# A change to a kernel

A Trainium2 kernel in raw Bass. Each change is traced through the code before it is run; then its result is given, and at the end why.

## The inputs

From the reference program:

~~~python
D_MODEL = 1024
BATCH = 1
SEQ = 512
DEPTH = 1
DEC_BATCH = 8
DEC_SEQ = 4
PAST_LEN = 256
PAGE_SIZE = 128
D_RNN = D_MODEL
RNN_BLOCKS = 16
RNN_BLOCK_W = D_RNN // RNN_BLOCKS
CONV_W = 4
LRU_C = 8.0
N_HEADS = 8
HEAD_DIM = 64
ATT_W = N_HEADS * HEAD_DIM
IDX_HEADS = 8
IDX_DIM = 64
TOPK_MAX = 256
QBLOCK = 128
N_BUCKETS = 32
MAX_DISTANCE = 128
D_FF = ((-(-8 * D_MODEL // 3) + 255) // 256) * 256
P_DIM = 256
EPS = 1e-6
IN_WIDTHS = (D_RNN, D_RNN, ATT_W, ATT_W, ATT_W, IDX_HEADS * IDX_DIM, IDX_DIM, IDX_HEADS, D_MODEL, D_MODEL)
D_IN = sum(IN_WIDTHS)
kernel_name = 'hybrid_rglru_dsa_decoder_step'
~~~

The reference program's inputs, by name, type and shape:

~~~text
x_prompt: float32 [1, 512, 1024]
x_sample: float32 [8, 4, 1024]
p_prompt: float32 [1, 1, 512, 256]
p_sample: float32 [1, 8, 4, 256]
cache_k: float32 [1, 20, 128, 8, 64]
cache_v: float32 [1, 20, 128, 8, 64]
cache_idx_k: float32 [1, 20, 128, 64]
state_rglru_h: float32 [1, 8, 1024]
state_conv: float32 [1, 8, 3, 1024]
page_table: int32 [8, 2]
rel_bias: float32 [32, 8]
norm_mix: float32 [1, 1024]
w_in: float32 [1, 1024, 6216]
conv_w: float32 [1, 4, 1024]
conv_b: float32 [1, 1024]
w_rg_a: float32 [1, 16, 64, 64]
b_rg_a: float32 [1, 1024]
w_rg_x: float32 [1, 16, 64, 64]
b_rg_x: float32 [1, 1024]
lru_lambda: float32 [1, 1024]
w_rnn_out: float32 [1, 1024, 1024]
w_att_out: float32 [1, 512, 1024]
w_o: float32 [1, 1024, 1024]
norm_ffn: float32 [1, 1024]
w_ffn_gate: float32 [1, 1024, 2816]
w_ffn_up: float32 [1, 1024, 2816]
w_ffn_down: float32 [1, 2816, 1024]
norm_ple: float32 [1, 1024]
w_ple_gate: float32 [1, 1024, 1024]
w_ple_proj: float32 [1, 256, 1024]
norm_final: float32 [1024]
~~~

## The kernel

This version passes the check below. Parts that the changes do not touch are left out, as marked.

~~~python
from contextlib import ExitStack
import numpy as np
import concourse.bass as bass
from concourse import mybir
F32 = mybir.dt.float32
F32R = mybir.dt.float32r
I32 = mybir.dt.int32
ALU = mybir.AluOpType
ACT = mybir.ActivationFunctionType
P = 128
D = 1024
DC = D // P
SEQ = 512
NB = 8
NJ = 4
NS = NB * NJ
# ... lines 17 to 20 left out
HD = 64
ATT = NH * HD
HP = NH // 2
PG = 128
# ... lines 25 to 42 left out
RING = 4
UC = 8
CW = 4
EXT = CW - 1 + SEQ + NB * (CW - 1 + NJ)
EO = EXT - (CW - 1)
EH = EO // 2
# ... lines 49 to 52 left out
R_MIX, R_FFN, R_PLE, R_FIN, R_CW, R_CB, R_BA, R_BX, R_LAM, R_SC, R_SH = 0, 1, 2, 3, 4, 8, 9, 10, 11, 12, 36
NR = 44
C_CP, C_CS, C_HP, C_HS, NC = 0, 3, 27, 28, 36
W_AT = dict(xr=0, gr=D, q=2 * D, k=2 * D + ATT, v=2 * D + 2 * ATT, iq=2 * D + 3 * ATT,
            ik=2 * D + 4 * ATT, ga=2 * D + 4 * ATT + HD + NH, gb=3 * D + 4 * ATT + HD + NH)
def plan_tiles():
# ... lines 59 to 62 left out
    tiles = [w_in("iq", j) for j in range(HP)] + [w_in("ik", 0, HD + NH)]
    for kind in ("q", "k", "v"):
        tiles += [w_in(kind, j) for j in range(HP)]
    tiles.append(w_in("xr", 0))
    for c in range(DC):
        tiles += [w_in("xr", c + 1)] * (c + 1 < DC) + [w_in("gr", c)]
    for j in range(DC):
        tiles += [w_in("ga", j), square("rnn", j, "w_rnn_out", "y")]
# ... lines 71 to 75 left out
    for f0, fn in FFN_HALVES:
        for f in range(f0, f0 + fn):
            tiles += [square("gate", f, "w_ffn_gate", "h"), square("up", f, "w_ffn_up", "h")]
# ... lines 79 to 105 left out
def plan_aux():
# ... lines 107 to 115 left out
    for c in range(DC):
        jobs += [("gate", c, 0, 0), ("gate", c, 0, 1), ("gate", c, 1, 0), ("gate", c, 1, 1)]
# ... lines 118 to 136 left out
def hybrid_decoder_step(nc, a, o):
# ... lines 138 to 140 left out
    def place(name, shape, dt=F32, over=None, plus=0):
        size = 4 * int(np.prod(shape[1:]))
        if over is None:
            spot[name] = free[0]
            free[0] += (size + 31) // 32 * 32
        else:
            spot[name] = spot[over] + plus
        assert spot[name] + size <= 229344, (name, spot[name] + size - 229344)
        return nc.alloc_sbuf_tensor_at(name, shape, dt, offset=spot[name])
    wraw = place("wraw", [P, RING, UC, P])
    whi = place("whi", [P, RING, UC, P], F32R)
    wlo = place("wlo", [P, RING, UC, P], F32R)
# ... lines 153 to 161 left out
    ikw = place("ikw", [P, T])
    ik2 = place("ik2", [P, T])
    score = [None] + [place(f"score{i}", [P, P * (i + 1)]) for i in range(1, TT)]
    score_s = place("score_s", [NS, SK + 8])
    mask0 = place("mask0", [P, P])
    ident = place("ident", [P, P])
    ones = place("ones", [P, P])
    prmT = place("prmT", [P, DC, NR])
    iwtok = place("iwtok", [P, TT + 1, NH])
    vtok_s = place("vtok_s", [NS, ATT])
# ... lines 172 to 177 stand in the diff
    tail = place("tail", [P, 1144])
    nbuf = hmul + [place(f"nbuf{i}", [P, T], F32, "tail", 4 * T * i) for i in range(2)]
    xtok = place("xtok", [P, TT + 1, D], F32, "act_hi")
    lines = place("lines", [NH, LW], F32, "act_hi", 22656)
    idxp = place("idxp", [P, NB * NPG, 2, HD], F32, "act_lo")
    iks = place("iks", [P, NB, PAST], F32, "act_lo", 8192)
    prm = place("prm", [NR, D], F32, "act_lo", 17408)
    onehot = place("onehot", [NBUCK, LW], F32, "act_lo", 21504)
    relb = place("relb", [NBUCK, NH], F32, "act_lo", 24064)
# ... lines 187 to 195 left out
    iktok = place("iktok", [P, TT + 1, HD + NH], F32, "act_hi", 7936)
# ... lines 197 to 209 left out
    bd = place("bd", [P, DC, 2, P], F32, "iqT")
    line = 4 * (EXT + 5)
    xe = [place(f"xe{i}", [P, EXT], F32, "x", line * i) for i in range(2)]
    xc = [place(f"xc{i}", [P, EO], F32, "x", line * (2 + i)) for i in range(2)]
    rq = [place("rq0", [P, EO], F32, "x", line * 4), place("rq1", [P, EO], F32, "act_lo", 22016)]
    ig = [place("ig0", [P, EO], F32, "x", line * 5), place("ig1", [P, EO], F32, "ikw", 1184)]
    sq = [place("sq0", [P, EO], F32, "x", line * 6), place("sq1", [P, EO], F32, "tail", 2304)]
    dec = [place("dec0", [P, EO], F32, "act_hi", 11040), place("dec1", [P, EO], F32, "act_lo", 15232)]
    stO = place("stO", [P, DC, NC], F32, "x", line * 7)
    hs = place("hs", [P, EO], F32, "tail")
# ... lines 220 to 240 left out
    with ctx:
# ... lines 242 to 245 left out
        w_loaded = sems("w_loaded", RING)
        w_hi, w_lo, w_used = sem("w_hi"), sem("w_lo"), sem("w_used")
# ... lines 248 to 250 left out
        small_in, bd_in, bias_in = sem("small_in"), sem("bd_in"), sem("bias_in")
# ... lines 252 to 267 left out
        lru_a, lru_v, bd_zero, xe_ok, tap0 = sem("lru_a"), sem("lru_v"), sem("bd_zero"), sem("xe_ok"), sem("tap0")
        xc_ok, q_lru, sqrt_ok, u_ok, hs_ok = sem("xc_ok"), sem("q_lru"), sem("sqrt_ok"), sem("u_ok"), sem("hs_ok")
# ... lines 270 to 286 left out
        def bank(job):
            return psX[AUX[job] % 2]
        y_order = [(t, 0) for t in range(TT)] + [(t, 1) for t in range(TT)] + [(TT, 0), (TT, 1)]
        y_pairs = [psD[:, 2 * (t % 2) + k, :] for t in (len(TILES) - 2, len(TILES) - 1) for k in range(2)]
        y_bank = [psX[2], psX[3], *y_pairs, psX[1 - AUX[("ss", 3)] % 2], bank(("ss", 3)), psX[2], psX[3]]
# ... lines 292 to 296 left out
        def chunk(tensor, c):
            return tensor[:, c, :] if isinstance(c, int) else tensor[:, bass.ds(c, 1), :].rearrange("p o t -> p (o t)")
        def got_tile(eng, t, it=0):
            eng.wait_ge(w_used, LAST_UNIT[t] + 1 + 4 * it)
        def got_job(eng, job):
            eng.wait_ge(aux_done, AUX[job] + 1)
        def read_job(ins, job):
            return ins.then_inc(aux_read[AUX[job] % 2], 1)
# ... lines 305 to 321 left out
                eng.wait_ge(xn_ok, c + 1)
        U = {k: FIRST[(k, 0)] for k in ("iq", "ik", "q", "k", "v", "xr", "ga", "gb", "wo", "pp", "pg")}
        U["pp2"] = FIRST[("pp", DC // 2)]
        h_last = (0, U["wo"], FIRST[("down", 0, True)])
        start_order = (TT, 0, 1, 2, 3)
        def columns(t):
            return (P * t, P * (t + 1)) if t < TT else (SEQ, T)
        def turned(job, tensor):
            _, t, k = job
# ... lines 331 to 336 stand in the diff
            def load(n, it=0):
                _, _, (w, r0, rc, c0, cc, _, _) = UNITS[n]
                if n >= RING:
                    sp.wait_ge(w_lo, n - RING + 1 + 4 * it)
                columns = slice(c0, c0 + cc) if isinstance(it, int) else bass.ds(c0 + 2 * P * it, cc)
                src = a[w][0, P * r0:P * (r0 + rc), columns].rearrange("(c p) n -> p c n", p=P)
                sp.dma_start(wraw[:, n % RING, 0:rc, 0:cc], src).then_inc(w_loaded[n % RING], 16)
            def pages(dst, pool, b, got):
                for g in range(NPG):
                    page = sp.value_load(pt[0:1, NPG * b + g:NPG * b + g + 1], min_val=0, max_val=n_pool - 1)
                    src = a[pool][0, bass.ds(page, 1)].rearrange("o s h d -> (o s) (h d)")
                    sp.dma_start(dst[:, g, :], src).then_inc(got, 16)
# ... lines 349 to 361 left out
            for n in range(2, RING):
# ... lines 363 to 367 left out
            for b in range(NB):
                for g in range(NPG):
                    page = sp.value_load(pt[0:1, NPG * b + g:NPG * b + g + 1], min_val=0, max_val=n_pool - 1)
                    src = a["cache_idx_k"][0, bass.ds(page, 1)].rearrange("o s d -> (o s) d")
                    sp.dma_start(idxp[:, NPG * b + g], src.unsqueeze(1).broadcast_to([PG, 2, HD])).then_inc(idxp_in, 16)
                if b == NB // 2 - 1:
                    load(RING)
                elif b == NB // 2 + 1:
                    load(RING + 1)
# ... lines 377 to 379 left out
            for n in range(RING + 2, 9):
# ... lines 381 to 385 left out
            sp.dma_start(o["idx_k_prompt"][0, 0].rearrange("(t p) d -> p t d", p=P),
                         iktok[:, 0:TT, 0:HD]).then_inc(out_done, 16)
            sp.dma_start(o["idx_k_sample"][0].rearrange("b j d -> (b j) d"),
                         iktok[0:NS, TT, 0:HD]).then_inc(out_done, 16)
# ... lines 390 to 403 left out
            for g, w in enumerate(("w_rg_a", "w_rg_x")):
                for h in range(2):
                    sp.dma_start(bd[HD * h:HD * (h + 1), :, g, HD * h:HD * (h + 1)],
                                 a[w][0].rearrange("(c h) k d -> h k c d", h=2)[h]).then_inc(bd_in, 16)
            load(16)
            for t in range(TT + 1):
# ... lines 410 to 412 left out
                dst = (o["k_prompt"][0, 0, P * t:P * (t + 1)].rearrange("s h d -> s (h d)") if t < TT
                       else o["k_sample"][0].rearrange("b j h d -> (b j) (h d)"))
                sp.dma_start(dst, ktok[t % 2][0:rows, :]).then_inc(ktok_out[t % 2], 16)
# ... lines 416 to 423 left out
            for t in range(TT + 1):
                job_read(sp, ("vout", t))
                dst = (o["v_prompt"][0, 0, P * t:P * (t + 1)].rearrange("s h d -> s (h d)") if t < TT
                       else o["v_sample"][0].rearrange("b j h d -> (b j) (h d)"))
                sp.dma_start(dst, vtok[:, t, :] if t < TT else vtok_s[:]).then_inc(out_done, 16)
# ... lines 429 to 439 left out
            job_read(sp, ("gate", DC - 1, 1, 1))
# ... lines 441 to 458 left out
            while n < U["gb"] + RING + 1:
# ... lines 460 to 469 left out
            for half, (f0, fn) in enumerate(FFN_HALVES):
                while n < FIRST[("gate", f0)]:
# ... lines 472 to 480 left out
            for t in range(TT + 1):
# ... lines 482 to 484 left out
                dst = (o["y_prompt"][0, P * t:P * (t + 1), :] if t < TT
                       else o["y_sample"].rearrange("b j d -> (b j) d"))
                sp.dma_start(dst, ytok[0:rows, t, :]).then_inc(out_done, 16)
            sp.wait_ge(out_done, 16 * (2 + TT + 1 + 4 + TT + 1))
            sp.wait_ge(ktok_out[0], 16 * 3)
            sp.wait_ge(ktok_out[1], 16 * 2)
            sp.wait_ge(x_saved, 16)
        @block.scalar
        def _(act):
            sc = nc.scalar
            steps = [0]
            def link(ins):
                steps[0] += 1
                ins.then_inc(act_step, 1)
# ... lines 499 to 504 stand in the diff
                if n >= RING:
                    act.wait_ge(w_used, n - RING + 1 + 4 * it)
                sc.copy(whi[:, n % RING, 0:rc, 0:cc], wraw[:, n % RING, 0:rc, 0:cc]).then_inc(w_hi, 1)
            def root(dst, src, signal):
                sc.activation(dst, src, ACT.Sqrt).then_inc(signal, 1)
            def start_square(i):
                t = start_order[i]
                rows = P if t < TT else NS
                act.wait_ge(x_in[t], 16)
                if i:
# ... lines 515 to 522 left out
            def start_hi(t):
                for k in range(2):
                    got_job(act, ("h", t, k))
                    dst, src = turned(("h", t, k), h_hi)
                    sc.copy(dst, src).then_inc(h0_hi, 1)
            def raw_out(t, k):
                got_job(act, ("x", t, k))
                dst, src = turned(("x", t, k), x)
                read_job(sc.copy(dst, src), ("x", t, k))
# ... lines 532 to 553 left out
            got_job(act, "xs")
            read_job(sc.copy(x[:, :, SEQ:T], bank("xs")[:, 0:DC * NS].rearrange("p (c s) -> p c s", s=NS)), "xs")
            round_weights(3)
            def decay_start():
                got_job(act, "prm")
                read_job(sc.copy(prmT[:], bank("prm")[:, 0:DC * NR].rearrange("p (c r) -> p c r", r=NR)), "prm")
                job_read(act, "prm")
                link(sc.activation(lru[:, 0, :], prmT[:, :, R_LAM], ACT.Abs))
                sc.activation(lru[:, 1, :], lru[:, 0, :], ACT.Exp, scale=-1.0).then_inc(lru_a, 1)
            n = 0
            for t in tiles_of("iq"):
                got_tile(act, t)
                read_tile(sc.copy(two(iqT[:, t, :]), acc(t)), t)
                round_weights(n + RING)
# ... lines 568 to 570 left out
                if n == U["ik"]:
                    for k in (0, 2):
                        got_job(act, ("iks", k))
                        dst = iks[:, 2 * k:2 * k + 2, :].rearrange("p b s -> p (b s)")
                        read_job(sc.copy(dst, bank(("iks", k))), ("iks", k))
            t = tiles_of("ik")[0]
            got_tile(act, t)
            link(sc.copy(two(ikw[0:HD + NH, :]), acc(t)[0:HD + NH]))
            sc.copy(two(ik2[0:HD, :]), acc(t)[0:HD])
            read_tile(sc.copy(two(ik2[HD:P, :]), acc(t)[0:HD]), t)
            round_weights(n + RING)
            n += 1
            def index_relu(s):
                got_job(act, ("idx", s))
# ... lines 585 to 587 left out
                read_job(sc.activation(relu[s % 2][:, 0:w], bank(("idx", s))[:, 0:w], ACT.Relu, scale=HD ** -0.5),
                         ("idx", s))
            def key_rows(t):
                rows = P if t < TT else NS
                got_job(act, ("kout", t))
# ... lines 593 to 597 left out
                read_job(sc.copy(ktok[t % 2][0:rows, :], bank(("kout", t))[0:rows, :]), ("kout", t))
            def value_rows(t):
                rows = P if t < TT else NS
                got_job(act, ("vout", t))
                dst = vtok[:, t, :] if t < TT else vtok_s[:]
                read_job(sc.copy(dst, bank(("vout", t))[0:rows, :]), ("vout", t))
            def past_keys(b):
                for g in range(NPG):
                    got_job(act, ("kts", b, g))
                    if b >= 4 and g == 0:
                        act.wait_ge(slogit_q, 1)
                    dst = kts[b % 4][:, :, PG * g:PG * (g + 1)]
                    src = bank(("kts", b, g))[:].rearrange("p (m s) -> p m s", s=PG)
                    read_job(sc.copy(dst, src), ("kts", b, g))
            for kind, dst, scale in (("q", qT, HD ** -0.5), ("k", kT, 1.0), ("v", vT, 1.0)):
                for t in tiles_of(kind):
# ... lines 614 to 629 left out
                    read_tile(sc.activation(two(dst[:, j, :]), acc(t), ACT.Copy, scale=scale), t)
                    round_weights(n + RING)
# ... lines 632 to 636 left out
            def sample_exp(g):
                job_read(act, ("smask", g))
                sc.activation(ps_s[:, g, :], ps_s[:, g, :], ACT.Exp, bias=sstat[:, g:g + 1], scale=-1.0,
                              accum_out=sstat[:, 2 + g:3 + g]).then_inc(sexp_ok, 1)
            def sample_turned():
                got_job(act, "spt")
                read_job(sc.copy(pts[:].rearrange("p a g q -> p (a g q)"), bank("spt")), "spt")
                got_job(act, "spn")
                read_job(sc.copy(ptn[:].rearrange("p g q -> p (g q)"), bank("spn")[0:NS, 0:2 * P]), "spn")
            def sample_out_hi():
                got_job(act, "so")
                sc.copy(act_hi[:, 8:FA, SEQ:T], bank("so")[:, 0:HP * NS].rearrange("p (m t) -> p m t", m=HP))\
                    .then_inc(so_hi, 1)
            def conv_line(c, t):
# ... lines 651 to 658 left out
                sc.copy(seqs(xe[s][:, S0:EXT])[:, :, 0:CW - 1],
                        prmT[:, c, R_SC:R_SH].rearrange("p (b i) -> p b i", b=NB)).then_inc(xe_ok, 1)
                sc.copy(xe[s][:, CW - 1:CW - 1 + HT], ps[:, 0, :]).then_inc(xe_ok, 1)
                sc.copy(xe[s][:, CW - 1 + HT:S0], ps[:, 1, 0:SEQ - HT]).then_inc(xe_ok, 1)
                read_tile(sc.copy(seqs(xe[s][:, S0:EXT])[:, :, CW - 1:ST],
                                  ps[:, 1, SEQ - HT:HT].rearrange("p (b j) -> p b j", j=NJ)), t)
                act.wait_ge(xe_ok, 3 * (c + 1))
                tile_is_read(act, "xr", c)
                sc.activation(xc[s][:], xe[s][:, 0:EO], ACT.Identity, scale=prmT[:, c, R_CW:R_CW + 1],
                              bias=prmT[:, c, R_CB:R_CB + 1]).then_inc(tap0, 1)
            def gates(c, which):
                s = c % 2
                if which:
                    pass
                elif c >= 2:
                    act.wait_ge(hs_ok, c - 1)
                elif c == 0:
                    act.wait_ge(lru_v, 1)
                    job_read(act, ("vout", TT))
# ... lines 678 to 688 stand in the diff
                        if c:
                            act.wait_ge(u_w, c)
                        sc.activation(dec[c // 5][:], rq[s][:], ACT.Exp, scale=lru[:, 6, c:c + 1],
                                      bias=lru[:, 6, c:c + 1]).then_inc(dec_ok, 1)
                        sc.activation(rq[s][:], rq[s][:], ACT.Tanh, scale=lru[:, 3, c:c + 1],
                                      bias=lru[:, 3, c:c + 1]).then_inc(q_lru, 1)
            def gelu_path(c, t):
                got_tile(act, t)
                if c >= 2:
# ... lines 698 to 703 left out
            def initial_states(c):
                act.wait_ge(decay_ok, c + 1)
                sc.copy(seqs(rq[c % 2][:, SEQ:EO])[:, :, CW - 2:CW - 1],
                        prmT[:, c, R_SH:NR].rearrange("p (b i) -> p b i", i=1)).then_inc(h0_ok, 1)
            def final_states(c):
                act.wait_ge(hs_ok, c + 1)
                sc.copy(stO[:, c, C_CP:C_CS], xe[c % 2][:, SEQ:S0])
                sc.copy(stO[:, c, C_CS:C_HP].rearrange("p (b i) -> p b i", b=NB),
                        seqs(xe[c % 2][:, S0:EXT])[:, :, NJ:ST])
                sc.copy(stO[:, c, C_HP:C_HS], hs[:, SEQ - 1:SEQ])
                sc.copy(stO[:, c, C_HS:NC].rearrange("p (b i) -> p b i", i=1),
                        seqs(hs[:, SEQ:EO])[:, :, ST - 1:ST]).then_inc(st_ok, 1)
            def y_upper(c):
# ... lines 717 to 719 left out
                sc.copy(act_hi[:, c, :], hmul[c % 2][:]).then_inc(y_hi, 1)
            past_keys(4)
            past_keys(5)
            past_keys(6)
            for tt in range(TT + 1):
                value_rows(tt)
            past_keys(7)
            conv_line(0, NTH[("xr", 0, False)])
            round_weights(n + RING)
# ... lines 729 to 734 stand in the diff
                    final_states(c - 1)
                gates(c, 1)
                if c == 0:
                    sample_turned()
                lru_root(c)
                if c >= 1:
                    y_upper(c - 1)
                if c + 1 < DC:
                    conv_line(c + 1, NTH[("xr", c + 1, False)])
                    round_weights(n + RING)
# ... lines 745 to 747 left out
                round_weights(n + RING)
# ... lines 749 to 752 left out
            def attend_exp(s):
                w = P * (block_of(s) + 1)
                job_read(act, ("qk", s))
                sc.activation(pr[s % 3][:, 0:w], pr[s % 3][:, 0:w], ACT.Exp, bias=stat[:, 24 + s % 2:25 + s % 2],
                              scale=-1.0, accum_out=stat[:, 26 + s % 2:27 + s % 2]).then_inc(exp_ok, 1)
            def attend_turned(s):
# ... lines 759 to 764 left out
                sc.copy(pT[s % 2][:, 0:block_of(s) + 1, :].rearrange("p k t -> p (k t)"), psX[2][:, 0:w])\
                    .then_inc(pT_ok, 1)
            def attend_out_hi(m):
                act.wait_ge(pv_done, TT * (m + 1))
                sc.copy(act_hi[:, 8 + m, 0:SEQ], psX[3][:]).then_inc(o_hi, 1)
# ... lines 770 to 776 left out
            def gate_tanh(k, t):
# ... lines 778 to 783 left out
                read_tile(sc.activation(two(sg[k % 2][:]), acc(t), ACT.Tanh, scale=0.5), t)
            def state_rows():
                for k, job in enumerate(("st_a", "st_b")):
                    got_job(act, job)
                    read_job(sc.copy(orow[:, SEQ * k:SEQ * (k + 1)], bank(job)[0:NC, :]), job)
            for i in range(2 * DC):
                attend(2 * i)
                if i % 2 == 0:
                    gate_tanh(i // 2, FIRST_TILE["ga"] + i)
                round_weights(n + RING)
# ... lines 794 to 798 left out
            def upper(dst, k, hi_ok, scale=1.0):
                sc.activation(dst, hmul[k % 2][:], ACT.Copy, scale=scale).then_inc(hi_ok, 1)
            for j in range(DC):
                gate_tanh(DC + j, FIRST_TILE["gb"] + 2 * j)
                round_weights(n + RING)
# ... lines 804 to 806 left out
                round_weights(n + 1 + RING)
# ... lines 808 to 810 left out
                if j >= 1 and j - 1 <= TT:
                    t = j - 1
                    c0, c1 = (P * t, P * (t + 1)) if t < TT else (SEQ, T)
                    got_job(act, ("p", t))
                    sc.copy(p_hi[:, :, c0:c1], bank(("p", t))[:, 0:2 * (c1 - c0)].rearrange("p (k t) -> p k t", k=2))\
# ... lines 816 to 819 left out
            def gained_hi(k, c, row):
                x_is_new(act, k, c)
                if c == 0:
                    act.wait_ge(w_used, h_last[k + 1])
                sc.activation(h_hi[:, c, :], x[:, c, :], ACT.Copy, scale=prmT[:, c, row:row + 1]).then_inc(g_hi, 1)
# ... lines 825 to 830 left out
            for j in range(DC):
                round_weights(n + RING)
# ... lines 833 to 841 left out
            def projection(j0, k):
                nonlocal n
                for i in range(DC // 2):
                    t = NTH[("pp", j0 + i, False)]
                    got_tile(act, t)
                    read_tile(sc.copy(two(pp[:, j0 + i, :]), acc(t)), t)
                    round_weights(n + RING)
# ... lines 849 to 851 left out
            def gate_pair(k, it, f, n, following):
                tile_is_read(act, "gate", k, it=it)
# ... lines 854 to 856 left out
                if not (isinstance(f, int) and f == 0):
                    tile_is_read(act, "up", k - 1, it=it)
                    upper(chunk(act_hi, f - 1), k - 1, f_hi)
            for half, (f0, fn) in enumerate(FFN_HALVES):
                def gates_of_two(it):
                    static = isinstance(it, int)
                    for u in range(2):
                        if static:
                            f = 2 * it + u
                            m = n + 2 * f
                            gate_pair(f0 + f, 0, f, m, [(m + RING, 0), (m + 1 + RING, 0)])
# ... lines 868 to 883 left out
            for j in range(DC):
                tile_is_read(act, "pg", j)
                sc.activation(sg[j % 2][:], sg[j % 2][:], ACT.Tanh, scale=0.5).then_inc(act_ok, 1)
                round_weights(n + RING)
                n += 1
                if j >= 1:
                    square(2, j - 1)
                    sc.activation(pp[:, j - 1, :], x[:, j - 1, :], ACT.Copy,
                                  scale=prmT[:, j - 1, R_FIN:R_FIN + 1]).then_inc(xf_ok, 1)
            square(2, DC - 1)
            sc.activation(pp[:, DC - 1, :], x[:, DC - 1, :], ACT.Copy,
                          scale=prmT[:, DC - 1, R_FIN:R_FIN + 1]).then_inc(xf_ok, 1)
            row_root(3)
            act.wait_ge(fs_a, 3)
            for t in range(TT + 1):
# ... lines 899 to 901 left out
                sc.activation(ytok[0:rows, t, 0:512], y_bank[i][0:rows, :], ACT.Copy,
                              scale=stat[0:rows, 48 + t:49 + t]).then_inc(y_half[0], 1)
        @block.vector
        def _(dve):
            v = nc.vector
            steps = [0]
            def link(ins):
                steps[0] += 1
                ins.then_inc(dve_step, 1)
                dve.wait_ge(dve_step, steps[0])
# ... lines 912 to 931 left out
            def start_lo(t):
                for k in range(2):
                    job = ("h", t, k)
                    dve.wait_ge(h0_hi, halves.index(job) + 1)
                    dst, src = turned(job, h_lo)
                    hi, _ = turned(job, h_hi)
                    read_job(v.tensor_tensor(dst, src, hi.bitcast(F32), ALU.subtract), job)
            def raw_out(t, k):
                got_job(dve, ("x", t, k))
                dst, src = turned(("x", t, k), x)
# ... lines 942 to 959 left out
            for k in (1, 3):
                got_job(dve, ("iks", k))
                dst = iks[:, 2 * k:2 * k + 2, :].rearrange("p b s -> p (b s)")
# ... lines 963 to 969 left out
            def conv_taps(c):
                s = c % 2
                dve.wait_ge(tap0, c + 1)
                for j in range(1, CW):
# ... lines 974 to 977 left out
                    else:
                        ins.then_inc(xc_ok, 1)
# ... lines 980 to 1014 left out
            def softplus_end():
# ... lines 1016 to 1021 left out
                v.tensor_scalar(lru[:, 5, :], prmT[:, :, R_BX], 0.5, None, ALU.mult).then_inc(lru_v, 1)
# ... lines 1023 to 1099 left out
            def recurrence(c):
# ... lines 1101 to 1112 left out
                v.memset(seqs(q[:, SEQ:EO])[:, :, 0:CW - 2], 0.0).then_inc(decay_ok, 1)
# ... lines 1114 to 1122 left out
                v.memset(seqs(u[:, SEQ:EO])[:, :, CW - 3:CW - 2], 1.0).then_inc(u_ok, 1)
# ... lines 1124 to 1127 left out
            def branch(c):
# ... lines 1129 to 1132 left out
                v.tensor_tensor(y_s, seqs(hs[:, SEQ:EO])[:, :, CW - 1:ST], y_s, ALU.mult).then_inc(yt_ok, 1)
# ... lines 1134 to 1176 left out
                    tile_is_read(dve, "ga", j)
# ... lines 1178 to 1186 left out
            def lower(dst, k, hi, hi_ok, lo_ok):
                dve.wait_ge(hi_ok, k + 1)
                v.tensor_tensor(dst, hmul[k % 2][:], hi.bitcast(F32), ALU.subtract).then_inc(lo_ok, 1)
# ... lines 1190 to 1193 left out
            for j in range(DC):
# ... lines 1195 to 1209 left out
                if j >= 1 and j - 1 <= TT:
# ... lines 1211 to 1213 left out
                    read_job(v.tensor_tensor(p_lo[:, :, c0:c1],
                                             bank(("p", tt))[:, 0:2 * (c1 - c0)].rearrange("p (k t) -> p k t", k=2),
# ... lines 1216 to 1226 left out
            def row_factor(k):
                job = ("ss", k)
                got_job(dve, job)
                factors = stat[:, 40:40 + TT + 1]
                v.tensor_scalar(factors[:, 0:TT], bank(job)[:, 0:TT], 1.0 / D, EPS, ALU.mult, ALU.add)
                read_job(v.tensor_scalar(factors[0:NS, TT:TT + 1], bank(job)[0:NS, TT:TT + 1], 1.0 / D, EPS,
# ... lines 1233 to 1261 left out
            def gated(k, it, f):
                if k >= 2:
                    tile_is_read(dve, "up", k - 2, it=it)
                scaled(k, it, NTH[("gate", k, False)])
# ... lines 1266 to 1274 left out
                if not (isinstance(f, int) and f == 0):
# ... lines 1276 to 1278 left out
            for half, (f0, fn) in enumerate(FFN_HALVES):
                def two_products(it):
                    for u in range(2):
                        if isinstance(it, int):
# ... lines 1283 to 1286 left out
                t0 = FIRST_TILE["gate"] + half * (2 * FA + DC)
# ... lines 1288 to 1321 left out
        def _(pool):
            g_ = nc.gpsimd
            steps = [0]
            def link(ins):
                steps[0] += 1
                ins.then_inc(pool_step, 1)
                pool.wait_ge(pool_step, steps[0])
            def lower_weights(n, it=0):
                if n >= len(UNITS):
# ... lines 1331 to 1336 stand in the diff
                    parts = 4
                for k in range(parts):
                    r0, r1 = rc * k // parts, rc * (k + 1) // parts
                    ins = g_.tensor_tensor(wlo[:, s, r0:r1, 0:cc], wraw[:, s, r0:r1, 0:cc],
                                           whi[:, s, r0:r1, 0:cc].bitcast(F32), ALU.subtract)
                    if n == 0 and k < 3:
                        ins.then_inc(w_first, 1)
                ins.then_inc(w_lo, 1)
            def y_lower(c):
# ... lines 1346 to 1351 left out
                g_.tensor_tensor(act_lo[:, c, :], hmul[c % 2][:], act_hi[:, c, :].bitcast(F32), ALU.subtract)\
                    .then_inc(y_lo, 1)
            def causal(ap, fill):
                return g_.affine_select(out=ap, in_=ap, compare_op=ALU.is_ge, fill=fill, base=0,
                                        pattern=[[-1, P]], channel_multiplier=1)
            def own_new_keys(ap, fill):
                v = ap.rearrange("p (b j) -> p b j", j=NJ)
                link(g_.affine_select(out=v, in_=v, compare_op=ALU.is_ge, fill=fill, base=0,
                                      pattern=[[-NJ, NB], [-1, NJ]], channel_multiplier=1))
                return g_.affine_select(out=v, in_=v, compare_op=ALU.is_ge, fill=fill, base=NJ - 1,
                                        pattern=[[NJ, NB], [0, NJ]], channel_multiplier=-1)
            link(g_.memset(ident[:], 0.0))
            g_.affine_select(out=ident[:], in_=ident[:], compare_op=ALU.not_equal, fill=1.0, base=0,
                             pattern=[[-1, P]], channel_multiplier=1).then_inc(ident_ok, 1)
            g_.memset(stat[:], 1.0).then_inc(pool_const, 1)
            g_.memset(iwtok[:], 0.0).then_inc(ident_ok, 1)
            link(g_.memset(mask0[:], 0.0))
            link(causal(mask0[:], OFF))
            for n in range(RING):
# ... lines 1371 to 1373 left out
            link(g_.memset(sel[:], 0.0))
            v = sel[:].rearrange("p g (b h j) -> p (g b) h j", b=NB // 2, h=NH)
            link(g_.affine_select(out=v, in_=v, compare_op=ALU.not_equal, fill=1.0, base=0,
                                  pattern=[[-NJ, NB], [0, NH], [-1, NJ]], channel_multiplier=1))
            link(g_.memset(hm[:], 1.0))
            link(g_.affine_select(out=hm[:], in_=hm[:], compare_op=ALU.is_ge, fill=0.0, base=0,
                                  pattern=[[-NS, NB // 2], [-NJ, NH]], channel_multiplier=1))
            g_.affine_select(out=hm[:], in_=hm[:], compare_op=ALU.is_ge, fill=0.0, base=NJ - 1,
                             pattern=[[NS, NB // 2], [NJ, NH]], channel_multiplier=-1).then_inc(pool_const, 1)
            def at_unit(n):
                if n == U["q"] + 1:
                    all_read(pool, "iq", HP)
                    link(g_.memset(iqbd[:], 0.0))
                    for h in range(2):
                        rows = slice(HD * h, HD * (h + 1))
                        dst = iqbd[rows].rearrange("p b (m h j) -> p b m h j", h=2, j=NJ)[:, :, :, h, :]
                        src = iqT[rows, :, SEQ:T].rearrange("p m (b j) -> p b m j", j=NJ)
                        for m in range(HP):
                            g_.tensor_copy(dst[:, :, m, :], src[:, :, m, :]).then_inc(iqbd_ok, 1)
# ... lines 1393 to 1397 left out
                if n == U["xr"] - 1:
                    pool.wait_ge(x_saved, 16)
                    for s in range(2):
                        ins = g_.memset(xe[s][:, 0:CW - 1], 0.0)
# ... lines 1402 to 1405 left out
                if U["ga"] <= n < U["gb"]:
                    for s in (2 * (n - U["ga"]), 2 * (n - U["ga"]) + 1):
# ... lines 1408 to 1416 left out
                        g_.tensor_tensor(tm[s % 2][:, 0:w], th[h % 2][:, SEQ - w:SEQ], m[:], ALU.add).then_inc(tm_ok, 1)
                if TILES[UNITS[n][0]][0] == "gr" and TILES[UNITS[n][0]][1] >= 1:
                    y_lower(TILES[UNITS[n][0]][1] - 1)
                lower_weights(n + RING)
# ... lines 1421 to 1425 left out
                if n == U["q"] + HP + 1:
# ... lines 1427 to 1429 left out
                    link(g_.memset(qbd[:], 0.0))
                    for h in range(2):
                        rows = slice(HD * h, HD * (h + 1))
                        for m in range(HP):
                            c0 = NJ * (2 * m + h)
                            g_.tensor_copy(qbd[rows, m, :, c0:c0 + NJ],
# ... lines 1436 to 1438 left out
                    g_.memset(bd[:], 0.0).then_inc(bd_zero, 1)
# ... lines 1440 to 1443 left out
                if n == U["ga"] - 3:
# ... lines 1445 to 1448 left out
            for f0, fn in FFN_HALVES:
                while n < FIRST[("gate", f0)]:
                    at_unit(n)
                    n += 1
                def four_units(it):
                    for u in range(4):
                        if isinstance(it, int):
                            at_unit(n + 4 * it + u)
                        else:
                            lower_weights(n + 4 + u + RING, it - 1)
# ... lines 1459 to 1464 left out
        def _(pe):
            te = nc.tensor
            def start_job(job):
                n = AUX[job]
                if n >= 2:
                    pe.wait_ge(aux_read[n % 2], n // 2)
                return bank(job)
            def end_job(ins):
                return ins.then_inc(aux_done, 1)
# ... lines 1474 to 1504 left out
            def run(n, it=0, begin=0, end=UC):
# ... lines 1506 to 1526 left out
                if end >= rc:
                    ins.then_inc(w_used, 1)
# ... lines 1529 to 1557 left out
            end_job(ins)
# ... lines 1559 to 1563 left out
            end_job(ins)
# ... lines 1565 to 1567 left out
            for n in range(4):
# ... lines 1569 to 1571 left out
                end_job(ins)
            pe.wait_ge(small_in, 32)
            w = LW // 2
            for k, job in enumerate(("lines_a", "lines_b")):
                b = start_job(job)
                end_job(te.matmul(b[0:NH, 0:w], relb[:], onehot[:, w * k:w * (k + 1)], start=True, stop=True))
# ... lines 1578 to 1581 left out
            end_job(ins)
# ... lines 1583 to 1586 left out
            kw = HD + NH
# ... lines 1588 to 1590 left out
            end_job(ins)
            def head_rows(h):
                return slice(HD * (h % 2), HD * (h % 2) + HD)
            def index_dots(s):
# ... lines 1595 to 1597 left out
                end_job(te.matmul(b[:, 0:P * (i + 1)], iqT[head_rows(h), h // 2, P * i:P * (i + 1)],
# ... lines 1599 to 1611 left out
            for g in range(2):
                ins = te.matmul(b[:, NH * g:NH * (g + 1)], sel[:, g, :], iwtok[0:NS, TT, :], start=True, stop=True)
            end_job(ins)
# ... lines 1615 to 1617 left out
            for q in range(NB):
                rows = slice(NS * (q % 4), NS * (q % 4) + NS)
                out = psX[2 + q // 4]
                te.matmul(out[rows, 0:PAST], iqbd[:, q, :], iks[:, q, :], start=True, stop=True,
                          tile_position=(0, NS * (q % 4)))
            for g in range(2):
                ins = te.matmul(psX[2 + g][:, PAST:SK], iqbd[:, 4 * g:4 * g + 4, :], ik2[:, SEQ:T],
# ... lines 1625 to 1629 left out
            for g in range(2):
                ins = te.matmul(b[0:NS, 0:SK], selT[:, g, :], rs_s[:, g, :], start=(g == 0), stop=(g == 1))
            end_job(ins)
            for n in range(U["k"] + 1, U["v"]):
                run(n)
            def rows_out(kind, src, t):
# ... lines 1636 to 1639 left out
                end_job(ins)
            def past_turn(q):
                pe.wait_ge(kpg_in[q % 2], 16 * NPG * (q // 2 + 1))
                for g in range(NPG):
# ... lines 1644 to 1646 left out
                    end_job(ins)
            def past_logits(g4):
                if g4 == 0:
                    pe.wait_ge(qbd_ok, 2 * HP)
                    for g in range(2):
                        for m in range(HP):
                            te.matmul(psX[2 + g][:, PAST:SK], qbd[:, m, 4 * g:4 * g + 4, :], kT[:, m, SEQ:T],
# ... lines 1654 to 1656 left out
                for m in range(HP):
                    for r in range(4):
                        rows = slice(NS * r, NS * r + NS)
                        ins = te.matmul(psX[2 + g4][rows, 0:PAST], qbd[:, m, 4 * g4 + r, :], kts[r][:, m, :],
                                        start=(m == 0), stop=(m == HP - 1), tile_position=(0, NS * r))
# ... lines 1662 to 1675 left out
            run_around(U["v"] + 2, k_rows_last)
            past_turn(1)
            run_around(U["v"] + 3, lambda: past_turn(2))
            past_turn(3)
            run_around(U["xr"], first_logits)
            past_turn(5)
            past_turn(6)
            all_read(pe, "v", HP)
            for t in range(TT + 1):
                rows_out("vout", vT, t)
# ... lines 1686 to 1699 stand in the diff
                for r in range(4):
                    pe.wait_ge(vpg_in[r], 16 * NPG * (g + 1))
                for k in range(NPG):
                    for r in range(4):
                        rows = slice(NS * r, NS * (r + 1))
                        ins = te.matmul(psX[2 + g][rows, :], pts[:, k, g, rows], vpg[r][:, k, :], start=False,
                                        stop=(k == NPG - 1), tile_position=(0, NS * r))
                ins.then_inc(spv_q, 1)
            def sample_gather():
                b = start_job("so")
                pe.wait_ge(own_ok, 2)
                for m in range(HP):
                    for g in range(2):
                        ins = te.matmul(b[:, NS * m:NS * (m + 1)], own[g][:, P * m:P * (m + 1)], selT2[:, g, :],
                                        start=(g == 0), stop=(g == 1))
                end_job(ins)
            pe.wait_ge(mask_ok, 1)
            for g in range(2):
                b = start_job(("smask", g))
                end_job(te.matmul(b[:, 0:SK], sel[:, g, :], score_s[:, 0:SK], start=True, stop=True))
            def sample_turns():
# ... lines 1721 to 1725 left out
                end_job(ins)
# ... lines 1727 to 1729 left out
                end_job(ins)
            run(U["xr"] + 1)
            gate_sums(0, 0)
            gate_sums(0, 1)
            run_around(U["xr"] + 2, sample_turns)
# ... lines 1735 to 1740 left out
            for c in range(1, DC):
                n = U["xr"] + 1 + 2 * c
# ... lines 1743 to 1749 left out
            def attend_products(s):
# ... lines 1751 to 1753 left out
                end_job(te.matmul(b[:, 0:w], qT[head_rows(h), h // 2, P * i:w], kT[head_rows(h), h // 2, 0:w],
# ... lines 1755 to 1765 left out
            def attend_values(p):
# ... lines 1767 to 1772 left out
                for k in range(i + 1):
                    for b in range(2):
                        h = head_of(2 * p + b)
                        ins = te.matmul(psX[3][head_rows(h), P * i:P * (i + 1)], vtok[:, k, HD * h:HD * (h + 1)],
                                        pT[b][:, k, :], start=(k == 0), stop=(k == i),
                                        tile_position=(0, HD * b))
# ... lines 1779 to 1787 left out
            for n in range(U["ga"], U["gb"]):
                u = n - U["ga"]
# ... lines 1790 to 1792 left out
                if n == U["ga"] + 1:
                    for k, job in enumerate(("st_a", "st_b")):
# ... lines 1795 to 1797 left out
                        end_job(ins)
# ... lines 1799 to 1801 left out
            for n in range(U["gb"] + 1, U["wo"]):
                run(n)
                k = n - U["gb"]
                if k >= 2 and k % 2 == 0 and k // 2 - 1 <= TT:
# ... lines 1806 to 1812 left out
                    end_job(ins)
            def sum_squares(k):
                b = start_job(("ss", k))
                pe.wait_ge(sqacc_ok, DC * k)
                for t in range(TT + 1):
                    c0, c1 = (P * t, P * (t + 1)) if t < TT else (SEQ, T)
                    ins = te.matmul(b[0:c1 - c0, t:t + 1], sqacc[:, c0:c1], ones[:, 0:1], start=True, stop=True)
                end_job(ins)
            def token_sums(k):
# ... lines 1822 to 1824 left out
                for half in range(2):
                    ins = te.matmul(held[:, half, 0:HT], ones[:], sqacc[:, HT * half:HT * (half + 1)],
# ... lines 1827 to 1887 left out
    arrays, ins, outs = {}, {}, {}
# ... lines 1889 to 1892 left out
        ins[name] = nc.dram_tensor(f"in_{name}", array.shape, _mybir.dt.from_np(array.dtype),
                                   kind="ExternalInput").ap()
# ... lines 1895 to 1899 left out
~~~

## The check

Each version is built for the chip and then run in the instruction-level simulator with its race detector on. The run must end, and the outputs must be finite and agree with the reference within bounds. A version can fail by a data race, a semaphore race, a deadlock, NaN or inf, wrong values, a read of memory that it has not written, or a refusal by the build. The simulator fills memory that was never written with NaN and refuses most reads of bytes that still belong to an earlier tile.

## Change 1, to the kernel above

~~~diff
--- before.py
+++ after.py
@@ -172,6 +172,7 @@
     lru = place("lru", [P, 8, DC])
     stat = place("stat", [P, 64])
     sstat = place("sstat", [P, 8])
+    crossed = place("crossed", [P, 2, DC])
     top8 = place("top8", [P, 8])
     pt = place("pt", [1, NB * NPG], I32)
     hmul = [place(f"hmul{i}", [P, T]) for i in range(2)]
@@ -331,6 +332,8 @@
             c0, c1 = columns(t)
             src = bank(job)[:, 0:4 * (c1 - c0)].rearrange("p (c s) -> p c s", s=c1 - c0)
             return tensor[:, 4 * k:4 * k + 4, c0:c1], src
+        def rounded_on_pool(n):
+            return isinstance(n, int) and U["xr"] + RING <= n < U["ga"] + 2 and n % 2 == 0
         block = ctx.enter_context(nc.Block())
         @block.sync
         def _(sp):
@@ -499,6 +502,8 @@
                 act.wait_ge(act_step, steps[0])
             def round_weights(n, it=0):
                 if n >= len(UNITS):
+                    return
+                if rounded_on_pool(n):
                     return
                 _, _, (_, _, rc, _, cc, _, _) = UNITS[n]
                 act.wait_ge(w_loaded[n % RING], 16 * (n // RING + 1 + it))
@@ -678,11 +683,16 @@
                 else:
                     act.wait_ge(sp_ok, 2)
                 for g, dst in (((0, rq[s]), (1, ig[s]))[which],):
-                    for k in range(2):
-                        job = ("gate", c, g, k)
-                        got_job(act, job)
-                        read_job(sc.activation(dst[:, EH * k:EH * (k + 1)], bank(job)[:, 0:EH], ACT.Tanh, scale=0.5,
-                                               bias=lru[:, 4 + g, c:c + 1]), job)
+                    job = ("gate", c, g, 0)
+                    got_job(act, job)
+                    read_job(sc.activation(dst[:, 0:EH], bank(job)[:, 0:EH], ACT.Tanh, scale=0.5,
+                                           bias=lru[:, 4 + g, c:c + 1]), job)
+                    job = ("gate", c, g, 1)
+                    got_job(act, job)
+                    for i, j in ((0, HD), (HD, 0)):
+                        ins = sc.activation(dst[i:i + HD, EH:EO], bank(job)[j:j + HD, 0:EH], ACT.Tanh, scale=0.5,
+                                            bias=crossed[j:j + HD, g, c:c + 1])
+                    read_job(ins, job)
                     if g == 0:
                         job_read(act, ("gate", c, 0, 0))
                         job_read(act, ("gate", c, 0, 1))
@@ -729,6 +739,9 @@
             n += 1
             sample_exp(0)
             sample_exp(1)
+            act.wait_ge(lru_v, 1)
+            sc.copy(crossed[HD:P, :, :], lru[0:HD, 4:6, :])
+            link(sc.copy(crossed[0:HD, :, :], lru[HD:P, 4:6, :]))
             for c in range(DC):
                 gates(c, 0)
                 if c >= 1:
@@ -1331,6 +1344,13 @@
                     return
                 _, _, (_, _, rc, _, cc, _, _) = UNITS[n]
                 s = n % RING
+                if rounded_on_pool(n):
+                    pool.wait_ge(w_loaded[s], 16 * (n // RING + 1))
+                    pool.wait_ge(w_used, n - RING + 1)
+                    for k in range(4):
+                        r0, r1 = rc * k // 4, rc * (k + 1) // 4
+                        ins = g_.tensor_copy(whi[:, s, r0:r1, 0:cc], wraw[:, s, r0:r1, 0:cc])
+                    ins.then_inc(w_hi, 1)
                 pool.wait_ge(w_hi, n + 1 + 4 * it)
                 parts = 4 if U["xr"] + RING <= n < U["ga"] + RING else 1
                 if n == 0:
@@ -1686,14 +1706,18 @@
             past_turn(7)
             past_logits(1)
             def gate_sums(c, g):
+                b = [start_job(("gate", c, g, k)) for k in range(2)]
+                if g == 0:
+                    pe.wait_ge(xc_ok, c + 1)
+                    if c == 0:
+                        pe.wait_ge(bd_in, 64)
                 for k in range(2):
-                    b = start_job(("gate", c, g, k))
-                    if g == 0 and k == 0:
-                        pe.wait_ge(xc_ok, c + 1)
-                        if c == 0:
-                            pe.wait_ge(bd_in, 64)
-                    end_job(te.matmul(b[:, 0:EH], bd[:, c, g, :], xc[c % 2][:, EH * k:EH * (k + 1)],
-                                      start=True, stop=True))
+                    for h in range(2):
+                        i, j = HD * h, HD * (h ^ k)
+                        ins = te.matmul(b[k][j:j + HD, 0:EH], bd[i:i + HD, c, g, i:i + HD],
+                                        xc[c % 2][i:i + HD, EH * k:EH * (k + 1)], start=True, stop=True,
+                                        tile_position=(i, j))
+                    end_job(ins)
             def new_values(g):
                 te.matmul(psX[2 + g][:], ptn[:, g, :], vtok_s[:], start=True, stop=False)
             def past_values(g):
~~~

### Trace

1. Inventory, in diff order.
- `crossed`: new SBUF buffer [128, 2, 8] F32, 64 bytes per partition.
- `rounded_on_pool(n)`: true for even static n with `U["xr"] + RING <= n < U["ga"] + 2`.
- ACT `round_weights`: returns for those n, so it drops their `w_loaded` wait, `w_used` wait, `whi` write and `w_hi` increment.
- ACT `gates`: half 0 as before. Half 1 becomes two 64-partition activations that cross halves, with bias from `crossed`.
- ACT before the c loop: waits `lru_v` 1, then makes two copies into `crossed`, the second under `link`.
- Pool `lower_weights`: for the moved n it waits `w_loaded` and `w_used`, makes four copies into `whi`, and increments `w_hi` on the last.
- PE `gate_sums`: both banks taken first, then four 64x64 tiled matmuls with one `end_job` per bank.

2. Unit numbers. There are 4 `iq`, 1 `ik` and 12 `q`/`k`/`v` tiles, each one unit of eight chunks, so `U["xr"]` = 17. The `xr`/`gr` section has 16 tiles, so `U["ga"]` = 33. Order: xr0 17, xr1 18, gr0 19, xr2 20, gr1 21, xr3 22, and so on to gr7 32. The moved n are 22, 24, ..., 34. Pool meets them in `at_unit(18)` to `at_unit(30)`, since `at_unit(m)` calls `lower_weights(m + RING)`. All are static, and the looped FFN calls are untouched by the `isinstance` test.

3. Are the Pool copy's own hazards covered? For n = 22, slot 2: `w_loaded[2]` must reach 16*(22//4+1) = 96, the sixth load (2, 6, 10, 14, 18, 22). `w_used` >= 19 means units 0 to 18 are finished, so slot 2's previous contents (unit 18) have been consumed. For n = 34: `w_loaded[2]` 144 and `w_used` 31. These are the same values ACT used. The four pieces cover rc = 8 as 0-2, 2-4, 4-6, 6-8. SBUF to SBUF on Pool is legal. The overwrite is safe.

4. Can the Pool wait on `w_used` deadlock? For n = 24 it needs unit 20 finished. Unit 20 was rounded by ACT and lowered in `at_unit(16)`. For n = 34 it needs unit 30, rounded and lowered by Pool itself in `at_unit(26)`. `y_lower(0)` is in `at_unit(21)`, ahead of unit 25, and ACT's `y_upper(0)` depends on gates of c = 1, not on weight 25. The lag stays four units, so no cycle shows.

5. Who increments `w_hi` now? Before, only ACT did, in unit order, so `w_hi >= n + 1` meant units 0 to n were rounded. Now ACT gives 21, 23, 25, ... and Pool gives 22, 24, .... Question: is ACT's increment for n+1 ordered after Pool's for n?
Take n = 22. ACT in iteration c = 0 does `conv_line(1)` (unit 18), calls `round_weights(22)`, which returns at once, goes through the gr0 path (unit 19), then calls `round_weights(23)`. That call waits `w_loaded[3]` for load 23 and `w_used` >= 20. Load 23 was issued after `w_lo >= 20`, so units 0 to 19 are lowered. PE needs only units up to 19 for `w_used` 20. None of these conditions names Pool's rounding of 22.
Pool meanwhile may be anywhere after lowering 21. Its four copies of unit 22 start after `w_used` 19 and the load, and take Pool time. So ACT's copy of 23 may complete first.

6. What does that do to the printed wait? Pool issues the four copies, the last with `ins.then_inc(w_hi, 1)`, and then runs `pool.wait_ge(w_hi, n + 1 + 4 * it)`, here `w_hi >= 23`. After units 0 to 21 the value is 22. The value 23 can come from Pool's increment for 22 or from ACT's for 23. In the second case the wait opens while Pool's copies may be in flight, and `g_.tensor_tensor(wlo..., wraw..., whi...)` reads `whi` with no completion established. The Trainium skill's GPSIMD page says a Pool instruction's completion gates only what waits on its semaphore. Each Q7 core keeps its own partitions, so real values might survive, but the wait no longer identifies its increment.

7. The middle and the end. At n = 28, ACT's 29 waits `w_used` 26 and load 29, which waits `w_lo` 26; Pool's 28 waits `w_used` 25. Again there is no edge. At n = 34, ACT's 35 needs `w_used` 32 and load 35 needs `w_lo` 32, so for these two waits lowering up to unit 31 is enough, and 34 need not be rounded. The pattern repeats for all seven moved units.
For Pool's odd n, `w_hi >= n + 1` after its own n-1 does need ACT's n, provided Pool's increment for n-1 has landed. ACT's later increments imply its earlier ones.

8. PE's wait before reading `whi` lies in `run`, whose lines are left out. If it takes `w_hi >= n + 1` before a `w_lo` wait, ACT's 23 can release unit 22 with unrounded bytes. That is not settled here. Step 6 rests on printed lines only.

9. `crossed` values. `crossed[64:128] = lru[0:64, 4:6]` and `crossed[0:64] = lru[64:128, 4:6]`. For channels 0-63, i = 0 and j = 64: the bank rows 64-127 are read with bias `crossed[64:128]`, which is the bias of channels 0-63. For i = 64, j = 0 the other half holds. Both rows 4 and 5 are ready at `lru_v` 1, the wait `gates(0, 0)` already made a few instructions later, so it adds no cycle. The `link` waits on the later of two in-order ACT copies. Values are right.

10. `gate_sums` values. k = 0: tiles (0,0) and (64,64) write rows 0-63 and 64-127. k = 1: (0,64) puts channels 0-63 in rows 64-127 and (64,0) puts channels 64-127 in rows 0-63, matching step 9. `EH` = 284 (`EO` = 568), within a bank. `bd` is block-diagonal, so the dropped off-diagonal blocks are zero. `start=True` clears only the quadrants each matmul writes.

11. Is there a bank conflict between row tiles? Row tiles 0 and 64 write one bank, but in different quadrants. The Trainium skill's PSUM page quotes AWS against different row tiles in one bank at a time, while the measured error it gives is for one bank and quadrant. The outputs here are disjoint in quadrants, so this remains a possible fault, not a shown one.

12. Taking both banks first: job m+1 needs job m-1 read, and m-1 is read without needing job m for it. The two half activations keep one `aux_read` increment, on the later one. This closes. The 64 bytes of growth cannot be totalled from the printed lines.

13. Weighing. The gate rewrite is consistent, with a lesser risk in the row tiles. The sharing of `w_hi` between ACT and Pool is the leading fault: from unit 22 on, a wait for n + 1 can be met by ACT's increment for n+1 instead of Pool's for n, with nothing ordering them. The expected first failure is a semaphore race on `w_hi`.

Verdict before the run: it fails with a semaphore race (chance of passing: 13 in 100).

### Result

The version failed with a semaphore race.

~~~text
SemaphoreRace: Activation (I-1660) increments semaphore 104:w_hi from 23 to 24 and is not ordered after Pool (I-4634)'s wait for it >= 23, which can be met by Pool (I-4632) (incremented it to 23) and also by this update: on hardware the wait may pass after either.
~~~

## Trying a fix

Step 5 found it: Pool's I-4632 brings w_hi to 23 for unit 22, ACT's I-1660 for unit 23 is unordered after it, and Pool's I-4634 waits for 23. Here ACT first waits for Pool's count.

~~~diff
--- before.py
+++ after.py
@@ -506,4 +506,6 @@
                 if rounded_on_pool(n):
                     return
+                if rounded_on_pool(n - 1):
+                    act.wait_ge(w_hi, n)
                 _, _, (_, _, rc, _, cc, _, _) = UNITS[n]
                 act.wait_ge(w_loaded[n % RING], 16 * (n // RING + 1 + it))
~~~

ACT now adds 23, 25, ..., 35 only after Pool's preceding even unit; Pool already waits for each odd unit before the next even one, so all increments follow unit order. The new risk is a deadlock: ACT waits on at_unit(18) to at_unit(30), whose printed y_lower calls need earlier ACT work. Left-out waits and the crossed row tiles of gate_sums remain lesser risks. Chance of passing: 80 in 100.

The patched version passed the check.

The pass confirms that the wait closes the race for all seven moved units without a deadlock in the simulator; the patched version was not run on a chip. It cures the fault and keeps the change. It gives up one overlap: ACT can no longer round an odd unit before Pool has rounded the even one before it. What the tries say of the needs of `y_lower` guesses at left-out lines.

## Why change 1 failed

A wait on a count raised by ones, as `w_hi` is, is sound only if every increment it did not count is ordered after the wait or after the increments it counted. The rule is that of counting semaphores, and the check enforces it. Before the change ACT alone incremented `w_hi`, in unit order, so it held by itself.

Harm on a chip is unclear: Pool's copy and subtract use the same partitions on the same core, and the Trainium skill's GPSIMD warning concerns different cores.

The trace in hindsight. Steps 5 and 6 decided it, and both hold. Recounted: seven moved units, 22 to 34; `w_loaded[2]` 96 and 144; `EH` 284. Step 2 rested on the left-out unit plan, and the message's 23 agrees with it. Its reason for the looped FFN calls is wrong: they pass an integer unit such as `n + 4 + u + RING` and carry the loop value in `it`, so the `isinstance` test does not exclude them; the bound `n < U["ga"] + 2` does. Step 8 rested on left-out lines of `run` and stays open for the failing version: if PE's wait counts `w_hi`, it could have let PE read unrounded bytes. The patched version still has the row-tile matmuls of step 11, and the simulator accepted them; whether the chip does was not run. The pass also settles, for the check only, the `crossed` bias, the space and the absence of deadlock weighed in steps 4, 9 and 12.

To carry over. When some producers of a counting semaphore move to another engine, check for every moved item that the old engine's next increment is ordered after the moved one's increment, or after every wait that must count it, and the reverse; otherwise the count no longer says which item is done.
